# RWKV prompt preparation: the scaled-key, r·k and decayed-r products move from the pool engine to the vector engine, with the pool's waits and setup memsets regrouped

A Trainium2 kernel in raw Bass, reviewed for correctness before it was run.

## The reference

~~~python
import jax, jax.numpy as jnp
from jax import lax
import numpy as np
D_MODEL = 1024
BATCH = 1
SEQ = 1024
DEPTH = 2
DEC_BATCH = 8
DEC_SEQ = 1
PAST_LEN = 1024
PAGE_SIZE = 128
HEAD_DIM = 64
N_A_HEADS = 8
A_WIDTH = N_A_HEADS * HEAD_DIM
N_Q_HEADS = 8
N_KV_HEADS = 2
GQA_GROUP = N_Q_HEADS // N_KV_HEADS
B_WIDTH = N_Q_HEADS * HEAD_DIM
KV_WIDTH = N_KV_HEADS * HEAD_DIM
MIX_WIDTH = A_WIDTH + B_WIDTH
DECAY_LORA = 64
AAA_LORA = 64
GATE_LORA = 160
A_PROJ = 3 * A_WIDTH + DECAY_LORA + AAA_LORA + GATE_LORA
B_PROJ = B_WIDTH + 2 * KV_WIDTH
IN_PROJ = A_PROJ + B_PROJ
WINDOW = 128
BLOCK = WINDOW
WIN_BUF = min(WINDOW, PAST_LEN)
D_FF = -(-8 * D_MODEL // (3 * 256)) * 256
ROPE_THETA = 10000.0
NORM_EPS = 1e-5
LNX_EPS = 64e-5
ATTN_SCALE = HEAD_DIM ** -0.5
kernel_name = "hybrid_rwkv7_swa_sink_decoder_step"
F32 = jnp.float32
def rmsnorm(x, g):
    xf = x.astype(F32)
    y = xf * lax.rsqrt(jnp.mean(xf * xf, axis=-1, keepdims=True) + NORM_EPS)
    return (y * g.astype(F32)).astype(x.dtype)
def rope(x, positions):
    half = HEAD_DIM // 2
    inv = ROPE_THETA ** (-jnp.arange(half, dtype=F32) / half)
    ang = positions.astype(F32)[:, None] * inv[None, :]
    cos = jnp.cos(ang)[:, None, :]
    sin = jnp.sin(ang)[:, None, :]
    xf = x.astype(F32)
    x1, x2 = xf[..., :half], xf[..., half:]
    return jnp.concatenate([x1 * cos - x2 * sin, x2 * cos + x1 * sin], axis=-1).astype(x.dtype)
def sink_softmax(s, mask, sink):
    s = jnp.where(mask, s, -jnp.inf)
    m = jnp.maximum(jnp.max(s, axis=-1, keepdims=True), sink)
    p = jnp.exp(s - m)
    return p / (jnp.sum(p, axis=-1, keepdims=True) + jnp.exp(sink - m))
def rwkv7_scan(r, decay, k, v, a_, b_, S0):
    def step(S, inp):
        r_t, w_t, k_t, v_t, a_t, b_t = inp
        sa = jnp.einsum('bhij,bhj->bhi', S, a_t)
        S = S * w_t[:, :, None, :] + sa[..., None] * b_t[:, :, None, :] + v_t[..., None] * k_t[:, :, None, :]
        y = jnp.einsum('bhij,bhj->bhi', S, r_t)
        return S, y
    seq = tuple(jnp.swapaxes(t, 0, 1) for t in (r, decay, k, v, a_, b_))
    S, y = lax.scan(step, S0, seq)
    return jnp.swapaxes(y, 0, 1), S
def rwkv7_mix(pa, shift_prev, S0, W, l):
    Bn, T, _ = pa.shape
    prev = jnp.concatenate([shift_prev[:, None].astype(pa.dtype), pa[:, :-1]], axis=1)
    xs = pa + W['mu'][l] * (prev - pa)
    r, k, v, wlo, alo, glo = jnp.split(
        xs, [A_WIDTH, 2 * A_WIDTH, 3 * A_WIDTH, 3 * A_WIDTH + DECAY_LORA, 3 * A_WIDTH + DECAY_LORA + AAA_LORA], axis=-1)
    w = -jax.nn.softplus(-(W['w0'][l] + jnp.tanh(wlo) @ W['w_decay_up'][l]).astype(F32)) - 0.5
    decay = jnp.exp(-jnp.exp(w))
    a = jax.nn.sigmoid((W['a0'][l] + alo @ W['w_a_up'][l]).astype(F32))
    g = jax.nn.sigmoid(glo) @ W['w_g_up'][l]
    hs = lambda t: t.reshape(Bn, T, N_A_HEADS, HEAD_DIM)
    kk = hs((k * W['k_k'][l]).astype(F32))
    kk = kk / jnp.maximum(jnp.sqrt(jnp.sum(kk * kk, axis=-1, keepdims=True)), 1e-12)
    k_mod = k.astype(F32) * (1.0 + (a - 1.0) * W['k_a'][l].astype(F32))
    rh, kh, vh, ah, dh = hs(r.astype(F32)), hs(k_mod), hs(v.astype(F32)), hs(a), hs(decay)
    y, S = rwkv7_scan(rh, dh, kh, vh, -kk, kk * ah, S0.astype(F32))
    mean = jnp.mean(y, axis=-1, keepdims=True)
    var = jnp.mean(jnp.square(y - mean), axis=-1, keepdims=True)
    yn = ((y - mean) * lax.rsqrt(var + LNX_EPS)).reshape(Bn, T, A_WIDTH)
    yn = yn * W['lnx_g'][l].astype(F32) + W['lnx_b'][l].astype(F32)
    bonus = (jnp.sum(rh * kh * W['r_k'][l].astype(F32), axis=-1, keepdims=True) * vh).reshape(Bn, T, A_WIDTH)
    out = (yn + bonus) * g.astype(F32)
    return out.astype(pa.dtype), pa[:, -1], S
def swa_banded(q, k, v, sink):
    Bn, T = q.shape[0], q.shape[1]
    nb = T // BLOCK
    qb = q.reshape(Bn, nb, BLOCK, N_KV_HEADS, GQA_GROUP, HEAD_DIM)
    def band(t):
        tb = t.reshape(Bn, nb, BLOCK, N_KV_HEADS, HEAD_DIM)
        prev = jnp.concatenate([jnp.zeros_like(tb[:, :1]), tb[:, :-1]], axis=1)
        return jnp.concatenate([prev, tb], axis=2)
    kb, vb = band(k), band(v)
    s = jnp.einsum('bnqkgd,bnskd->bnkgqs', qb, kb).astype(F32) * ATTN_SCALE
    i = jnp.arange(BLOCK)
    j = jnp.arange(2 * BLOCK)
    n = jnp.arange(nb)
    diff = i[:, None] - j[None, :] + BLOCK
    kpos = n[:, None] * BLOCK - BLOCK + j[None, :]
    mask = ((diff >= 0) & (diff < WINDOW))[None] & (kpos >= 0)[:, None, :]
    mask = mask[None, :, None, None]
    p = sink_softmax(s, mask, sink[None, None, :, :, None, None])
    o = jnp.einsum('bnkgqs,bnskd->bnqkgd', p.astype(vb.dtype), vb)
    return o.reshape(Bn, T, B_WIDTH)
def swa_step(q, k, v, kbuf, vbuf, sink, positions):
    Bn, T = q.shape[0], q.shape[1]
    kc = jnp.concatenate([kbuf.astype(k.dtype), k], axis=1)
    vc = jnp.concatenate([vbuf.astype(v.dtype), v], axis=1)
    qg = q.reshape(Bn, T, N_KV_HEADS, GQA_GROUP, HEAD_DIM)
    s = jnp.einsum('btkgd,bskd->bkgts', qg, kc).astype(F32) * ATTN_SCALE
    kpos = positions[0] - WIN_BUF + jnp.arange(WIN_BUF + T)
    diff = positions[:, None] - kpos[None, :]
    mask = ((diff >= 0) & (diff < WINDOW))[None, None, None]
    p = sink_softmax(s, mask, sink[None, :, :, None, None])
    o = jnp.einsum('bkgts,bskd->btkgd', p.astype(vc.dtype), vc).reshape(Bn, T, B_WIDTH)
    return o, kc[:, -WIN_BUF:], vc[:, -WIN_BUF:]
def decoder_layer(x, l, positions, shift_prev, S0, kbuf, vbuf, W):
    Bn, T, _ = x.shape
    h = rmsnorm(x, W['attn_norm'][l])
    proj = h @ W['w_in'][l]
    pa, pb = proj[..., :A_PROJ], proj[..., A_PROJ:]
    ya, new_shift, S_new = rwkv7_mix(pa, shift_prev, S0, W, l)
    q = pb[..., :B_WIDTH].reshape(Bn, T, N_Q_HEADS, HEAD_DIM)
    k = pb[..., B_WIDTH:B_WIDTH + KV_WIDTH].reshape(Bn, T, N_KV_HEADS, HEAD_DIM)
    v = pb[..., B_WIDTH + KV_WIDTH:].reshape(Bn, T, N_KV_HEADS, HEAD_DIM)
    q = rope(q, positions)
    k = rope(k, positions)
    sink = W['sinks'][l].reshape(N_KV_HEADS, GQA_GROUP).astype(F32)
    if kbuf is None:
        yb = swa_banded(q, k, v, sink)
        new_k, new_v = k[:, T - WIN_BUF:], v[:, T - WIN_BUF:]
    else:
        yb, new_k, new_v = swa_step(q, k, v, kbuf, vbuf, sink, positions)
    mixed = jnp.concatenate([ya, yb.astype(ya.dtype)], axis=-1) @ W['w_out'][l]
    x = x + mixed
    h2 = rmsnorm(x, W['ffn_norm'][l])
    x = x + (jax.nn.silu(h2 @ W['w_gate'][l]) * (h2 @ W['w_up'][l])) @ W['w_down'][l]
    return x, new_shift, S_new, new_k, new_v
def setup_inputs(seed: int = 0) -> dict:
    key = jax.random.key(seed)
    ks = iter(jax.random.split(key, 32))
    nrm = lambda shape, scale: scale * jax.random.normal(next(ks), shape, F32)
    x_prompt = nrm((BATCH, SEQ, D_MODEL), 1.0)
    x_sample = nrm((DEC_BATCH, DEC_SEQ, D_MODEL), 1.0)
    state_rwkv = nrm((DEPTH, DEC_BATCH, N_A_HEADS, HEAD_DIM, HEAD_DIM), 0.2)
    state_shift = nrm((DEPTH, DEC_BATCH, A_PROJ), 1.0)
    cache_k_win = nrm((DEPTH, DEC_BATCH, WIN_BUF, N_KV_HEADS, HEAD_DIM), 1.0)
    cache_v_win = nrm((DEPTH, DEC_BATCH, WIN_BUF, N_KV_HEADS, HEAD_DIM), 1.0)
    attn_norm = 1.0 + nrm((DEPTH, D_MODEL), 0.02)
    w_in = nrm((DEPTH, D_MODEL, IN_PROJ), D_MODEL ** -0.5)
    mu = jax.random.uniform(next(ks), (DEPTH, A_PROJ), F32)
    w0 = jax.random.uniform(next(ks), (DEPTH, A_WIDTH), F32, -6.0, -0.5)
    w_decay_up = nrm((DEPTH, DECAY_LORA, A_WIDTH), 0.1 * DECAY_LORA ** -0.5)
    a0 = nrm((DEPTH, A_WIDTH), 0.1)
    w_a_up = nrm((DEPTH, AAA_LORA, A_WIDTH), 0.5 * AAA_LORA ** -0.5)
    w_g_up = nrm((DEPTH, GATE_LORA, A_WIDTH), GATE_LORA ** -0.5)
    k_k = 0.85 + nrm((DEPTH, A_WIDTH), 0.05)
    k_a = 1.0 + nrm((DEPTH, A_WIDTH), 0.05)
    r_k = nrm((DEPTH, N_A_HEADS, HEAD_DIM), 0.1)
    lnx_g = 1.0 + nrm((DEPTH, A_WIDTH), 0.02)
    lnx_b = nrm((DEPTH, A_WIDTH), 0.02)
    sinks = nrm((DEPTH, N_Q_HEADS), 0.5)
    w_out = nrm((DEPTH, MIX_WIDTH, D_MODEL), MIX_WIDTH ** -0.5)
    ffn_norm = 1.0 + nrm((DEPTH, D_MODEL), 0.02)
    w_gate = nrm((DEPTH, D_MODEL, D_FF), D_MODEL ** -0.5)
    w_up = nrm((DEPTH, D_MODEL, D_FF), D_MODEL ** -0.5)
    w_down = nrm((DEPTH, D_FF, D_MODEL), D_FF ** -0.5)
    final_norm = 1.0 + nrm((D_MODEL,), 0.02)
    return {"x_prompt": x_prompt, "x_sample": x_sample, "state_rwkv": state_rwkv, "state_shift": state_shift,
            "cache_k_win": cache_k_win, "cache_v_win": cache_v_win, "attn_norm": attn_norm, "w_in": w_in,
            "mu": mu, "w0": w0, "w_decay_up": w_decay_up, "a0": a0, "w_a_up": w_a_up, "w_g_up": w_g_up,
            "k_k": k_k, "k_a": k_a, "r_k": r_k, "lnx_g": lnx_g, "lnx_b": lnx_b, "sinks": sinks,
            "w_out": w_out, "ffn_norm": ffn_norm, "w_gate": w_gate, "w_up": w_up, "w_down": w_down,
            "final_norm": final_norm}
def reference(x_prompt, x_sample, state_rwkv, state_shift, cache_k_win, cache_v_win, attn_norm, w_in, mu, w0,
              w_decay_up, a0, w_a_up, w_g_up, k_k, k_a, r_k, lnx_g, lnx_b, sinks, w_out, ffn_norm, w_gate, w_up,
              w_down, final_norm):
    W = dict(attn_norm=attn_norm, w_in=w_in, mu=mu, w0=w0, w_decay_up=w_decay_up, a0=a0, w_a_up=w_a_up,
             w_g_up=w_g_up, k_k=k_k, k_a=k_a, r_k=r_k, lnx_g=lnx_g, lnx_b=lnx_b, sinks=sinks, w_out=w_out,
             ffn_norm=ffn_norm, w_gate=w_gate, w_up=w_up, w_down=w_down)
    Bp, Tp = x_prompt.shape[0], x_prompt.shape[1]
    Ts = x_sample.shape[1]
    pos_p = jnp.arange(Tp, dtype=jnp.int32)
    pos_s = PAST_LEN + jnp.arange(Ts, dtype=jnp.int32)
    xp, xs = x_prompt, x_sample
    p_S, p_sh, p_k, p_v = [], [], [], []
    s_S, s_sh, s_k, s_v = [], [], [], []
    for l in range(DEPTH):
        shift0 = jnp.zeros((Bp, A_PROJ), xp.dtype)
        S0 = jnp.zeros((Bp, N_A_HEADS, HEAD_DIM, HEAD_DIM), F32)
        xp, sh, S, kw, vw = decoder_layer(xp, l, pos_p, shift0, S0, None, None, W)
        p_S.append(S); p_sh.append(sh); p_k.append(kw); p_v.append(vw)
        xs, sh, S, kw, vw = decoder_layer(xs, l, pos_s, state_shift[l], state_rwkv[l], cache_k_win[l],
                                          cache_v_win[l], W)
        s_S.append(S); s_sh.append(sh); s_k.append(kw); s_v.append(vw)
    y_prompt = rmsnorm(xp, final_norm)
    y_sample = rmsnorm(xs, final_norm)
    return (y_prompt, y_sample, jnp.stack(p_S), jnp.stack(p_sh), jnp.stack(p_k), jnp.stack(p_v),
            jnp.stack(s_S), jnp.stack(s_sh), jnp.stack(s_k), jnp.stack(s_v))
_drawn_inputs = setup_inputs
def setup_inputs(seed=0):
    import zlib
    import numpy as np
    out = dict(_drawn_inputs(seed))
    spreads = {}
    factors = {'w_decay_up': 8.0,
     'lnx_g': 5.024,
     'lnx_b': 4.817,
     'sinks': 8.0,
     'ffn_norm': 2.679,
     'final_norm': 2.802}
    for name, (base, spread) in spreads.items():
        noise = np.random.default_rng([zlib.crc32(name.encode()), seed]).standard_normal(out[name].shape)
        drawn = base * np.exp(spread * noise) if base else spread * noise
        out[name] = __import__('jax').numpy.asarray(drawn.astype(out[name].dtype))
    for name, factor in factors.items():
        out[name] = (out[name] * factor).astype(out[name].dtype)
    return out
~~~

## The kernel before

This version passed the check below.

Parts that the change does not touch are left out, as marked.

~~~python
from contextlib import ExitStack, contextmanager
import numpy as np
import concourse.bass as bass
from concourse import mybir
F32 = mybir.dt.float32
F32R = mybir.dt.float32r
ALU = mybir.AluOpType
ACT = mybir.ActivationFunctionType
AX = mybir.AxisListType
L = 2
DM = 1024
KT = DM // 128
NP_, NS = 1024, 8
T = NP_ + NS
NC3, CW = 3, T // 3
HD = 64
NPAIR = 4
CH = 64
NCH = NP_ // CH
FF = 2816
NFF = FF // 128
NIN = 21
UL = NIN + KT + 3 * NFF
U = 1024
WIN = 128
NBLK = NP_ // WIN
CDEC = float(np.exp(-0.5))
SCALE = HD ** -0.5
EPS, LNX_EPS = 1e-5, 64e-5
ENGINES = ("tensor", "vector", "scalar", "pool")
CREDIT = 6000
PAR = {}
# ... lines 33 to 37 left out
NPAR = _at
CST = {}
# ... lines 40 to 43 left out
NCST = _at
CHUNK_CREDIT = 200
# ... lines 46 to 138 left out
BASE = 16512
END = 229344
HH, HL, PJ = 0, KT * T, 2 * KT * T
EX = PJ + NIN * T
TOTAL = (END - BASE) // 4
RING = TOTAL - 9 * U
FIXED = RING - NCST - 160
def program(nc, d, steps):
    with ExitStack() as ctx:
        fence = ctx.enter_context(nc.sbuf_tensor("fence", [128, (nc.sbuf_bytes_remaining - 64) // 4], F32))
# ... lines 149 to 160 left out
        bank = [ctx.enter_context(nc.psum_tensor(f"bank{i}", [128, 512], F32)) for i in range(8)]
# ... lines 162 to 201 left out
        QT = PJ + 15 * T
        nkk = at("neg_kk", 4 * T, HH)[:, :].rearrange("p (k t) -> p k t", k=4)
        yar = at("y_heads", 4 * T, HH)[:, :].rearrange("p (k t) -> p k t", k=4)
        bk = at("bk_heads", 8 * NP_, HL)[:, :].rearrange("p (k m t) -> p k m t", k=4, m=8)
        b_up = lambda o: bk[:, o, :, 64:192].rearrange("p m (q t) -> p m q t", q=2)
        k_up = lambda o: bk[:, o].rearrange("p m (w t) -> p m w t", w=4)[:, :, 0:4:3, :]
        bb = at("b_heads", 4 * T, EX)[:, :].rearrange("p (k t) -> p k t", k=4)
        ar_t = at("ar_heads", PJ - HH + 4 * T, HH)
        a_dn, r_dn = (lambda o, off=off: ar_t[:, off + T * o:off + T * o + T] for off in (0, PJ - HH))
        def ar_of(rows, o, n):
            v = ar_t[rows, T * o + CH * n:T * o + CH * n + CH]
            return bass.AP(v.tensor, v.offset, [v.ap[0], [PJ - HH, 2], [1, CH]])
        lw_t = at("w_log_decay", 4 * NCH * 65, QT)
        lw = lw_t[:, :].rearrange("p (k n t) -> p k n t", k=4, n=NCH)
        lw_flat = lw_t[:, :].rearrange("p (k m) -> p k m", k=4)
        at_ = [at("e_a_term0", T, RING + 7256), at("e_a_term1", T, QT + 4160)]
# ... lines 218 to 221 left out
        NX = at("c_NX", 4096, EX)[:, :].rearrange("p (f b s) -> p f b s", f=2, b=32)
# ... lines 223 to 227 left out
        e2_t = at("e_exp_up", 4 * NCH * 65, RING)
        e2 = e2_t[:, :].rearrange("p (k n t) -> p k n t", k=4, n=NCH)
        e2_flat = e2_t[:, :].rearrange("p (k m) -> p k m", k=4)
        wda = at("e_w_decay_a", 1024, RING + 4160)[:, :].rearrange("p (w n) -> p w n", w=2)
        smask = at("e_scan_mask", NCH * 65, RING + 5184)
        nrm = at("e_k_norm", T, RING + 6224)
        GM = [at(f"c_gram{q}", 1024, RING + 1024 * q)[:, :].rearrange("p (e k t) -> p e k t", e=2, k=4) for q in range(2)]
        BKT = at("c_BK_t", 512, RING + 2048)[:, :].rearrange("p (k t) -> p k t", k=4)
        AV = [at(f"c_SA_V{q}", 512, RING + 2560 + 512 * q)[:, :].rearrange("p (e k t) -> p e k t", e=2, k=4) for q in range(2)]
        SA0 = at("c_SA0", 256, RING + 3584)[:, :].rearrange("p (k t) -> p k t", k=4)
        St = [at(f"c_S{q}", 256, RING + 3840 + 256 * q)[:, :].rearrange("p (k t) -> p k t", k=4) for q in range(2)]
        elim = [at(f"c_N{f}", 1024, RING + 4608 + 2304 * f) for f in range(2)]
        inv = [at(f"c_T{f}", 1024, RING + 5632 + 2304 * f) for f in range(2)]
        prod = [at(f"c_NT{f}", 256, RING + 6656 + 2304 * f) for f in range(2)]
        lo, hi = slice(0, 64), slice(64, 128)
        HEAD = (lo, hi)
# ... lines 244 to 246 left out
        SD = sp("states", 2048)[:, :].rearrange("p (k b i) -> p k b i", k=4, b=8)
# ... lines 248 to 255 left out
        sem = lambda n: ctx.enter_context(nc.semaphore(n))
# ... lines 257 to 264 left out
        tensor_val, scalar_val, vector_val = (sem(n) for n in ("tensor_values", "scalar_values", "vector_values"))
        att_out, att_back = sem("att_out"), sem("att_back")
        sync_idle, tensor_idle, vector_idle, scalar_idle, pool_idle = (sem(n + "_idle") for n in ("sync", *ENGINES))
        raw_in = [sem(f"w_raw_in{s}") for s in range(3)]
        w_high = sem("w_high_ready")
        w_low = sem("w_low_ready")
        PER_SLOT = (32, 32, 31)
# ... lines 272 to 282 left out
        tk = lambda n: slice(n * CH, (n + 1) * CH)
        chunks = lambda v: v[:, 0:NP_].rearrange("p (m q t) -> p m q t", m=8, q=2)
        steps65 = lambda v: v.rearrange("p (m q) t -> p m q t", q=2)
        @block.sync
        def _(eng):
# ... lines 288 to 302 left out
            for l in e.layers(L):
# ... lines 304 to 324 left out
                eng.dma_start(row("o_pk"), kro[:, 0:128]).then_inc(k_out, e.load("k_out"))
                eng.dma_start(row("o_pv"), proj[:, 20, NP_ - WIN:NP_]).then_inc(k_out, e.load("k_out", "k_out"))
                eng.wait_ge(scalar_steps, e.at("v_new"))
                eng.dma_start(row("o_sk").rearrange("p (b t) -> p b t", b=8), Kw).then_inc(window_out, e.load("window_out"))
# ... lines 329 to 333 left out
                eng.dma_start(smask[:, :], d["smask"]).then_inc(lora_in, e.load("lora_in", "lora_in"))
                eng.dma_start(d["att_keep"].rearrange("p (k t) -> p k t", k=4), hl[:, 4:8, :].bitcast(F32)).then_inc(att_out, e.load("att_out", "att_out"))
                eng.wait_ge(vector_steps, e.at(f"S_new{NCH - 1}"))
                eng.dma_start(row("o_ps").rearrange("p (k t) -> p k t", k=4), St[0]).then_inc(state_out, e.load("state_out", "state_out"))
# ... lines 338 to 340 left out
                eng.dma_start(wg, row("wg").rearrange("p (w n) -> p w n", w=2)).then_inc(wg_in, e.load("wg_in", "wg_in"))
                eng.wait_ge(att_out, e.at("att_out"))
                eng.dma_start(att_low, d["att_keep"].rearrange("p (k t) -> p k t", k=4)).then_inc(att_back, e.load("att_back", "att_back"))
                eng.wait_ge(vector_steps, e.at("dec_y"))
# ... lines 345 to 369 left out
            for s in range(3):
                eng.wait_ge(raw_in[s], (L * PER_SLOT[s] + 2) * 16)
        @block.gpsimd
        def _(eng):
            e = Count(steps, "pool")
            eng.sem_inc(pool_steps, CREDIT)
            def fill_low(l, k, i=0, per=0):
                dl, kk = after(k)
                g = (l + dl) * UL + kk + i * per
                eng.wait_ge(w_high, g + 1)
                eng.tensor_tensor(wl[slot(kk)][:, :], raw[slot(kk)][:, :], wh[slot(kk)][:, :].bitcast(F32),
                                  ALU.subtract).then_inc(w_low, 1)
            for k in range(3):
                fill_low(0, k)
            for l in e.layers(L):
                with eng.Fori(0, 5) as i, e.rounds("wa", 5, i):
                    for j in range(3):
                        fill_low(l, 3 + j, i, 3)
                for k in range(18, NIN):
                    fill_low(l, k)
                eng.wait_ge(tensor_steps, e.at("win_last"))
                eng.sem_inc(pool_idle, 1)
                for v in (kd[:, :, 0:WIN], vp[0], vp[1], bdq):
                    eng.memset(v, 0.0).then_inc(pool_steps, e.step())
                eng.memset(stat[:, :], 0.0).then_inc(pool_steps, e.step("att_zero"))
                eng.wait_ge(scalar_steps, e.at("att_high_dec"))
                eng.wait_ge(vector_steps, e.at("att_low_dec"))
                eng.wait_ge(k_out, e.at("k_out"))
                eng.sem_inc(pool_idle, 1)
                eng.memset(lw[:, :, :, 0], 0.0).then_inc(pool_steps, e.step("lw_zero"))
                eng.wait_ge(window_out, e.at("window_out"))
                for o in range(4):
                    eng.tensor_tensor(ksq[:, o, :], proj[:, 4 + o, :], proj[:, 4 + o, :], ALU.mult).then_inc(pool_steps, e.step(f"ksq{o}"))
                eng.wait_ge(att_out, e.at("att_out"))
                for o in range(4):
                    if o == 3:
                        eng.wait_ge(vector_steps, e.at("b3"))
                        eng.wait_ge(tensor_steps, e.at("kk_spread3"))
                        for f in range(2):
                            eng.memset(inv[f][:, :], 0.0).then_inc(pool_steps, e.step())
                        eng.wait_ge(pool_steps, e.mine())
                        for f in range(2):
                            eng.memset(inv[f][:, 0:1024:33], 1.0).then_inc(pool_steps, e.step(f"unit{f}"))
                    eng.wait_ge(vector_steps, e.at(f"kmod{o}"))
                    eng.wait_ge(scalar_steps, e.at(f"exp_up{o}"))
                    eng.tensor_tensor(k_up(o), chunks(proj[:, 4 + o, :]), steps65(e2[:, o, :, 1:65]), ALU.mult).then_inc(pool_steps, e.step(f"k_up{o}"))
                    eng.wait_ge(pool_steps, e.mine())
                    eng.tensor_tensor(proj[:, 4 + o, 0:NP_], proj[:, o, 0:NP_], proj[:, 4 + o, 0:NP_], ALU.mult).then_inc(pool_steps, e.step(f"rk{o}"))
                    eng.wait_ge(pool_steps, e.mine())
                    eng.wait_ge(scalar_steps, e.at(f"exp_down{o}"))
                    eng.tensor_tensor(chunks(r_dn(o)), chunks(proj[:, o, :]), steps65(lw[:, o, :, 1:65]), ALU.mult).then_inc(pool_steps, e.step(f"r_down{o}"))
                eng.wait_ge(shift_out, e.at("shift_out"))
                eng.tensor_copy(pend, lw[:, :, :, 64]).then_inc(pool_steps, e.step("p_end"))
                eng.wait_ge(vector_steps, e.at("ab3"))
                eng.memset(St[0], 0.0).then_inc(pool_steps, e.step("S_zero"))
                for h in range(2):
                    eng.wait_ge(pool_steps, e.mine())
                    eng.memset(Tt[64 * h + 32:64 * h + 64, :, :, :, 0:32], 0.0).then_inc(pool_steps, e.step("T12_zero" if h else None))
                eng.wait_ge(pool_steps, e.mine())
                eng.wait_ge(att_back, e.at("att_back"))
                eng.sem_inc(pool_idle, 1)
                eng.tensor_copy(hl[:, 4:8, :], att_low).then_inc(pool_steps, e.step("att_low_back"))
                with eng.Fori(0, NC3) as c, e.rounds("fin", NC3, c):
                    seg = bass.ds(c * CW, CW)
                    for o in range(4):
                        eng.wait_ge(scalar_steps, e.at(f"fin_high{o}"))
                        eng.sem_inc(pool_idle, 1)
                        eng.tensor_tensor(hl[:, o, seg], fyc[o][:, :], hh[:, o, seg].bitcast(F32), ALU.subtract).then_inc(pool_steps, e.step(f"fin_low{o}"))
                    e.also("fin_low3_all")
                for k in range(NIN, NIN + KT + 3):
                    fill_low(l, k)
                with eng.Fori(0, NFF // 2) as i, e.rounds("ff", NFF // 2, i):
                    for j in range(6):
                        fill_low(l, NIN + KT + 3 + j, i, 6)
        @block.scalar
        def _(eng):
            e = Count(steps, "scalar")
            eng.sem_inc(scalar_steps, CREDIT)
            eng.sem_inc(scalar_att, CHUNK_CREDIT)
            att = Chunk(steps, "scalar_att")
            eng.sem_inc(scalar_val, CHUNK_CREDIT)
            val = Chunk(steps, "scalar_val")
            eng.sem_inc(scalar_soft, CHUNK_CREDIT)
            soft = Chunk(steps, "scalar_soft")
            a = eng.activation
            def fill_high(l, k, i=0, per=0, used=None):
# ... lines 456 to 484 left out
            for l in e.layers(L):
# ... lines 486 to 488 left out
                with eng.Fori(0, 5) as i, e.rounds("wa", 5, i):
                    for j in range(3):
# ... lines 491 to 495 left out
                        eng.copy(raw9[:, bass.ds(3 * i + j, 1), :].rearrange("p a t -> p (a t)"),
                                        proj[:, bass.ds(3 * i + j, 1), NP_ - 1:T].rearrange("p a t -> p (a t)")).then_inc(scalar_steps, e.step("raw9_last" if j == 2 else f"raw9_{j}"))
                        fill_high(l, 3 + j, i, 3, f"wa_mm{j}2")
                for k in range(15, NIN):
# ... lines 500 to 504 left out
                for g in range(2):
                    eng.wait_ge(vector_steps, e.at("kd_last"))
                    eng.copy(kro[64 * g:64 * g + 64, :], kd[64 * g:64 * g + 64, g, NP_:NP_ + 136]).then_inc(scalar_steps, e.step(f"k_tail{g}"))
                eng.wait_ge(scalar_steps, e.mine())
                eng.wait_ge(window_in, e.at("window_in"))
                eng.copy(Kw[:, :, 127], kro[:, 128:136]).then_inc(scalar_steps, e.step("k_new"))
                eng.copy(Vw[:, :, 127], proj[:, 20, NP_:T]).then_inc(scalar_steps, e.step("v_new"))
                eng.wait_ge(pool_steps, e.at("att_zero"))
                eng.wait_ge(vector_steps, e.at("rq_last"))
# ... lines 514 to 573 left out
                eng.wait_ge(tensor_steps, e.at("d_place"))
                eng.copy(hh[:, 4:8, NP_:T], bank[0][:, 0:32].rearrange("p (k t) -> p k t", k=4)).then_inc(scalar_steps, e.step("att_high_dec"))
                eng.wait_ge(vector_steps, e.at("edge_put"))
                a(proj[0:64, 12, :], proj[0:64, 12, :], ACT.Tanh).then_inc(scalar_steps, e.step("tanh"))
# ... lines 578 to 581 left out
                def lora(o):
                    eng.wait_ge(tensor_steps, e.at(f"lora{o}"))
                    for q in range(2):
                        a(lw[:, o, 8 * q:8 * q + 8, 1:65], bank[q][:, :].rearrange("p (n t) -> p n t", n=8),
                                 ACT.Sigmoid, bias=pc("w0", o)).then_inc(scalar_steps, e.step(f"lw{o}{q}"))
                    for q in range(2):
                        a(bb[:, o, 512 * q:512 * q + 512], bank[3 + q][:, :], ACT.Sigmoid, bias=pc("a0", o)).then_inc(scalar_steps, e.step(f"a{o}{q}"))
                    a(lwd[:, o, :], bank[2][:, 0:8], ACT.Sigmoid, bias=pc("w0", o)).then_inc(scalar_steps, e.step())
                    a(bb[:, o, NP_:T], bank[2][:, 8:16], ACT.Sigmoid, bias=pc("a0", o)).then_inc(scalar_steps, e.step(f"lora_ev{o}"))
                    if o > 1:
                        eng.wait_ge(vector_steps, e.at(f"kmod{o - 2}"))
                    eng.wait_ge(scalar_steps, e.mine())
                    a(at_[o % 2][:, :], bb[:, o, :], ACT.Identity, bias=omka[:, o:o + 1], scale=pc("k_a", o)).then_inc(scalar_steps, e.step(f"a_term{o}"))
# ... lines 595 to 602 left out
                for o in range(4):
                    eng.wait_ge(vector_steps, e.at(f"log_sum{o}"))
                    a(e2_flat[:, o, :], lw_flat[:, o, :], ACT.Exp, scale=CDEC).then_inc(scalar_steps, e.step(f"exp_up{o}"))
                    eng.wait_ge(scalar_steps, e.mine())
                    a(lw_flat[:, o, :], lw_flat[:, o, :], ACT.Exp, scale=-CDEC).then_inc(scalar_steps, e.step(f"exp_down{o}"))
                a(wdec, lwd, ACT.Exp, scale=-CDEC).then_inc(scalar_steps, e.step("wdec"))
                eng.wait_ge(vector_steps, e.at("b_dec"))
# ... lines 610 to 710 left out
        def _(eng):
# ... lines 712 to 738 left out
            for l in e.layers(L):
# ... lines 740 to 743 left out
                with eng.Fori(0, 5) as i, e.rounds("wa", 5, i):
                    for j in range(3):
# ... lines 746 to 749 left out
                        else:
                            eng.wait_ge(vector_steps, e.at("shifted2", back=1))
                        tt(dif[:, 0:NP_ - 1], tile(0, NP_ - 1), tile(1, NP_), ALU.subtract).then_inc(vector_steps, e.step())
                        eng.wait_ge(vector_steps, e.mine())
                        stt(tile(1, NP_), dif[:, 0:NP_ - 1], par[:, bass.ds(3 * i + (PAR["mu"] + j), 1)], tile(1, NP_),
                                   ALU.mult, ALU.add).then_inc(vector_steps, e.step(f"shifted{j}"))
                mu = par[:, PAR["mu"]:PAR["mu"] + 15]
# ... lines 757 to 763 left out
                eng.wait_ge(vector_steps, e.mine())
                tt(proj[:, 0:15, NP_:T], raw9[:, :, 1:9], edge, ALU.add).then_inc(vector_steps, e.step("edge_put"))
                eng.wait_ge(rope_in, e.at("rope_in"))
                eng.sem_inc(vector_idle, 1)
# ... lines 768 to 776 left out
                for g in range(2):
                    for c in range(NC3):
                        kt = kd[:, g, WIN + c * CW:WIN + (c + 1) * CW]
                        eng.wait_ge(tensor_steps, e.at(f"rk{g}{c}"))
                        eng.wait_ge(vector_steps, e.mine())
                        tt(rt[:, c, :], bank[3 + c][:, 0:CW], sin[:, cs(c)], ALU.mult).then_inc(vector_steps, e.step())
# ... lines 783 to 862 left out
                eng.wait_ge(scalar_steps, e.at("att_high_dec"))
                tt(hl[:, 4:8, NP_:T], bank[0][:, 0:32].rearrange("p (k t) -> p k t", k=4), hh[:, 4:8, NP_:T].bitcast(F32),
                          ALU.subtract).then_inc(vector_steps, e.step("att_low_dec"))
                heads = c_("heads").rearrange("p (k h) -> p k h", k=4)
# ... lines 867 to 873 left out
                def log_sum(o):
                    eng.wait_ge(scalar_steps, e.at(f"lw{o}1"))
                    eng.wait_ge(pool_steps, e.at("lw_zero"))
                    eng.wait_ge(lora_in, e.at("lora_in"))
                    eng.tensor_tensor_scan(lw_flat[:, o, :], smask[:, :], lw_flat[:, o, :], 0.0, ALU.mult, ALU.add).then_inc(vector_steps, e.step(f"log_sum{o}"))
                def scaled(o):
                    eng.wait_ge(scalar_steps, e.at(f"exp_down{o}"))
                    tt(chunks(a_dn(o)), chunks(nkk[:, o, :]), steps65(lw[:, o, :, 0:64]), ALU.mult).then_inc(vector_steps, e.step())
                    eng.wait_ge(att_out, e.at("att_out"))
                    tt(b_up(o), chunks(bb[:, o, :]), steps65(e2[:, o, :, 1:65]), ALU.mult).then_inc(vector_steps, e.step(f"ab{o}"))
                log_sum(0)
                log_sum(1)
                for c in range(NC3):
                    eng.wait_ge(scalar_steps, e.at(f"knorm{c}"))
                    ts(nrm[0:8, cs(c)], nrm[0:8, cs(c)], 1e-12, None, ALU.max).then_inc(vector_steps, e.step())
                    eng.wait_ge(vector_steps, e.mine())
                    eng.reciprocal(nrm[0:8, cs(c)], nrm[0:8, cs(c)]).then_inc(vector_steps, e.step(f"kk_recip{c}"))
                for o in range(4):
                    kt = proj[:, 4 + o, :]
                    for c in range(NC3):
                        eng.wait_ge(tensor_steps, e.at(f"kk_spread{o}"))
                        stt(nkk[:, o, cs(c)], bank[5 + c][:, 0:CW], negkk[:, o:o + 1], kt[:, cs(c)], ALU.mult, ALU.mult).then_inc(vector_steps, e.step(f"nkk{o}" if c == 2 else None))
                    if o > 1:
                        log_sum(o)
                    eng.wait_ge(scalar_steps, e.at(f"a_term{o}"))
                    eng.wait_ge(pool_steps, e.at(f"ksq{o}"))
                    eng.wait_ge(vector_steps, e.at(f"nkk{o}"))
                    tt(kt, kt, at_[o % 2][:, :], ALU.mult).then_inc(vector_steps, e.step(f"kmod{o}"))
                    stt(bb[:, o, :], nkk[:, o, :], -1.0, bb[:, o, :], ALU.mult, ALU.mult).then_inc(vector_steps, e.step(f"b{o}"))
                    if o:
                        scaled(o - 1)
                eng.wait_ge(vector_steps, e.at("b3"))
                scaled(3)
                eng.tensor_copy(bdec, bb[:, :, NP_:T]).then_inc(vector_steps, e.step("b_dec"))
                eng.wait_ge(tensor_steps, e.at("X03"))
                eng.wait_ge(vector_steps, e.mine())
                eng.tensor_copy(NX[hi, 0, 24:32, :], bank[7][hi, :].rearrange("p (n s) -> p n s", n=8)).then_inc(vector_steps, e.step("X_ev031"))
                eng.wait_ge(vector_steps, e.mine())
                block_rows = lambda h, w: slice(64 * h + 32 * w, 64 * h + 32 * w + 32)
                def blocks_in(f, h, w):
                    r = block_rows(h, w)
                    eng.transpose(elim[f][r, :].rearrange("p (s t) -> p s t", s=32),
                                  NX[r, f, :, 32 * w:32 * w + 32].rearrange("p b s -> p s b")).then_inc(vector_steps, e.step(f"N_in{f}{h}{w}"))
                def eliminate(f, first, last):
                    N, W = elim[f], inv[f][:, :].rearrange("p (t s) -> p t s", t=32)
                    for j in range(first, last):
                        left, done = 31 - j, j + 1
                        pr = prod[f][:, 0:left * done].rearrange("p (t s) -> p t s", t=left)
                        eng.wait_ge(vector_steps, e.mine() if j > first else e.at(f"N_in{f}11") if j == 0 else e.at(f"gone{f}_{j - 1}"))
                        tt(pr, bcast(N[:, 32 * j + j + 1:32 * j + 32], 2, done), bcast(W[:, j, 0:done], 1, left), ALU.mult).then_inc(vector_steps, e.step())
                        eng.wait_ge(vector_steps, e.mine())
                        tt(W[:, j + 1:32, 0:done], W[:, j + 1:32, 0:done], pr, ALU.add).then_inc(vector_steps, e.step(f"gone{f}_{j}"))
                def blocks_out(f, h, w):
                    r = block_rows(h, w)
                    eng.transpose(Tt[r, f, :, :, 32 * w:32 * w + 32].rearrange("p k n t -> p t (k n)"),
                                  inv[f][r, :].rearrange("p (t s) -> p t s", t=32)).then_inc(vector_steps, e.step(f"T_out{f}{h}{w}"))
                def corner_out(f, h):
                    r = block_rows(h, 0)
                    eng.transpose(T11[r, f].rearrange("p b s -> p s b"),
                                  inv[f][r, :].rearrange("p (t s) -> p s t", t=32)).then_inc(vector_steps, e.step(f"T11_out{f}{h}"))
                for o in range(4):
                    eng.wait_ge(scalar_steps, e.at(f"X_ev0{o}{int(o < 3)}"))
                for h in range(2):
                    for w in range(2):
                        blocks_in(0, h, w)
                eng.wait_ge(pool_steps, e.at("unit1"))
                eliminate(0, 0, 31)
                eng.wait_ge(vector_steps, e.mine())
# ... lines 942 to 955 left out
                FIRST = (0, 0, 5, 8, 13, 16, 21, 24, 29, 31)
# ... lines 957 to 993 left out
                with eng.Fori(0, 2) as i, e.rounds("dp", 2, i):
                    col = lambda v: bcast(v.rearrange("p a t -> p (a t)"), 2, 64)
                    tile = lambda t, q: col(t[:, bass.ds(i * 2 + q, 1), NP_:T])
                    S = [SD[:, bass.ds(i * 2 + j, 1)].rearrange("p a b i -> p (a b) i") for j in range(2)]
                    banked = lambda b: bank[b][:, :].rearrange("p (b i) -> p b i", b=8)
# ... lines 999 to 1021 left out
                    for j in range(2):
                        eng.wait_ge(vector_steps, e.at(f"dp_y_of{j}"))
                        eng.sem_inc(vector_idle, 1)
                        eng.tensor_reduce(yar[:, bass.ds(i * 2 + j, 1), NP_:T].rearrange("p a t -> p (a t)"), t3[j], AX.X, ALU.add).then_inc(vector_steps, e.step(f"dec_y{j}"))
                    e.also("dec_y")
                eng.wait_ge(vector_steps, e.mine())
                tt(proj[:, 4:8, NP_:T], proj[:, 4:8, NP_:T], proj[:, 0:4, NP_:T], ALU.mult).then_inc(vector_steps, e.step())
                for o in range(4):
                    ts(rkd[:, o, :], bdones, pc("r_k", o), None, ALU.mult).then_inc(vector_steps, e.step("rk_dec" if o == 3 else None))
# ... lines 1031 to 1080 left out
        def _(eng):
# ... lines 1082 to 1088 left out
            def norm(p):
                for c in range(NC3):
# ... lines 1091 to 1095 left out
                    last.then_inc(tensor_steps, e.step(f"{p}{c}_ss"))
            def unit(k, i=0, per=0):
                eng.wait_ge(w_low, layer[0] * UL + k + i * per + 1)
                return slot(k)
# ... lines 1100 to 1110 left out
            for l in e.layers(L):
                layer[0] = l
                norm("n1")
                with eng.Fori(0, 5) as i, e.rounds("wa", 5, i):
                    for j in range(3):
                        s = unit(j, i, 3)
                        for c in range(NC3):
                            if j == 0:
# ... lines 1119 to 1124 left out
                for k in range(15, NIN):
                    s = unit(k)
                    for c in range(NC3):
                        eng.wait_ge(scalar_steps, e.at(f"wb_ev{k - 1}{c}" if k > 15 else f"wa_ev2{c}"))
# ... lines 1129 to 1139 left out
                for g in range(2):
                    for c in range(NC3):
                        if g:
                            eng.wait_ge(vector_steps, e.at(f"kd0{c}"))
                        mm(bank[c][:, 0:CW], dup[:, 128 * g:128 * g + 128], proj[:, 19, cs(c)], start=True, stop=True)
                        mm(bank[3 + c][:, 0:CW], rdup[:, 128 * g:128 * g + 128], proj[:, 19, cs(c)], start=True, stop=True).then_inc(tensor_steps, e.step(f"rk{g}{c}"))
                eng.wait_ge(vector_steps, e.at("kd_last"))
                eng.wait_ge(pool_steps, e.at("att_zero"))
# ... lines 1148 to 1213 left out
                for h in range(8):
                    s2 = 2 * (h % 2) + h // 4
                    last = mm(bank[1][:, 8 * h:8 * h + 8], sel[:, 128 * s2:128 * s2 + 128], proj[:, 15 + h // 2, NP_:T],
                              start=True, stop=True)
                last.then_inc(tensor_steps, e.step("d_qz"))
# ... lines 1219 to 1250 left out
                def lora(o):
# ... lines 1252 to 1257 left out
                    for w in range(2):
                        last = mm(bank[2][:, 8 * w:8 * w + 8], wda[:, w, oc], proj[:, 12, NP_:T], start=True, stop=True)
                    last.then_inc(tensor_steps, e.step(f"lora{o}"))
                def spread(o):
# ... lines 1262 to 1322 left out
                    eng.wait_ge(vector_steps, e.at(f"gram{n}"))
                    eng.wait_ge(scalar_steps, e.at(f"v_ev{n}"))
                    if n:
                        eng.wait_ge(scalar_steps, e.at(f"sa0_{n - 1}_1"))
                        eng.wait_ge(tensor_steps, e.at(f"y{n - 1}"))
                    kh = k_rows[n % 2]
                    for h in range(2):
                        for o in range(4):
                            last = mm(bank[4 + h][HEAD[h], 64 * o:64 * o + 64], GM[n % 2][kh, h, o, 0:64], AV[n % 2][kh, h, o, :],
                               start=(o == 0), stop=False, skip_group_check=True)
                    last.then_inc(tensor_steps, e.step(f"s0_{n}"))
                def corner(n, h, w):
                    f, b = n // 8, n % 8
                    left, right = slice(64 * h, 64 * h + 32), slice(64 * h + 32, 64 * h + 64)
                    if w == 0:
                        eng.wait_ge(vector_steps, e.at(f"T_out{f}{h}1"))
                        if n:
                            eng.wait_ge(scalar_steps, e.at(f"t21_ev{n - 1}_{h}"))
                        if n == 0 or n == 8:
                            for o in range(4):
                                eng.wait_ge(scalar_steps, e.at(f"X_ev{f}{o}{int((f, o) != (0, 3))}"))
                        for o in range(4):
                            last = mm(bank[7][left, 256 + 32 * o:288 + 32 * o], NX[right, f, 8 * o + b, 0:32], Tt[right, f, o, b, 32:64], start=True, stop=True)
                        last.then_inc(tensor_steps, e.step(f"z{n}_{h}"))
                    else:
                        eng.wait_ge(vector_steps, e.at(f"T11_out{f}{h}"))
                        eng.wait_ge(scalar_steps, e.at(f"z_ev{n}_{h}"))
                        for o in range(4):
                            last = mm(bank[7][left, 384 + 32 * o:416 + 32 * o], T11[left, f, 8 * o + b, :], Zs[left, n % 2, 32 * o:32 * o + 32],
                                      start=True, stop=True)
                        last.then_inc(tensor_steps, e.step(f"t21_{n}_{h}"))
                for o in range(4):
                    eng.wait_ge(scalar_steps, e.at(f"X_ev1{o}1"))
                eng.wait_ge(pool_steps, e.at("r_down3"))
                grams(0)
                corner(0, 0, 0)
                keys(0)
                corner(0, 1, 0)
                values(0)
                corner(0, 0, 1)
                from_values(0)
                corner(0, 1, 1)
                eng.wait_ge(pool_steps, e.at("T12_zero"))
                eng.wait_ge(pool_steps, e.at("S_zero"))
                corner(1, 0, 0)
                corner(1, 1, 0)
                for n in range(NCH):
                    q, more, bh = n % 2, n + 1 < NCH, b_rows[n % 2]
                    if n:
                        eng.wait_ge(vector_steps, e.at(f"S_new{n - 1}"))
                    eng.wait_ge(tensor_steps, e.at(f"s0_{n}"))
                    for o in range(4):
                        for h in range(2):
                            last = mm(bank[4 + h][HEAD[h], 64 * o:64 * o + 64], a_dn(o)[HEAD[h], tk(n)], St[q][HEAD[h], o, :],
                                      start=False, stop=True, skip_group_check=True)
                    last.then_inc(tensor_steps, e.step(f"s1_{n}"))
                    if more:
                        grams(n + 1)
                    for h in range(2):
                        eng.wait_ge(scalar_steps, e.at(f"sa0_{n}_{h}"))
                        if n % 8 == 0:
                            eng.wait_ge(vector_steps, e.at(f"T_out{n // 8}{h}0"))
                        eng.wait_ge(scalar_steps, e.at(f"t21_ev{n}_{h}"))
                        for o in range(4):
                            last = mm(bank[6 + h][bh, 64 * o:64 * o + 64], Tt[HEAD[h], n // 8, o, n % 8, :], SA0[HEAD[h], o, :], start=True, stop=True)
                        last.then_inc(tensor_steps, e.step(f"s2_{n}_{h}"))
                    if more:
# ... lines 1390 to 1402 left out
                    for o in range(4):
                        for h in range(2):
                            mm(bank[5 - h][HEAD[h], 64 * o:64 * o + 64], St[q][HEAD[h], o, :], r_dn(o)[HEAD[h], tk(n)], start=True, stop=False)
                        for h in range(2):
                            last = mm(bank[5 - h][HEAD[h], 64 * o:64 * o + 64], AV[q][:, h, o, :], GM[q][:, h, o, 64:128], start=False, stop=True)
# ... lines 1408 to 1451 left out
                for k in range(KT):
                    s = unit(NIN + k)
                    for c in range(NC3):
                        if k:
# ... lines 1456 to 1459 left out
                with eng.Fori(0, NFF // 2) as i, e.rounds("ff", NFF // 2, i):
                    for j in range(2):
                        for w, n in ((0, "g"), (1, "u")):
                            s = unit(NIN + KT + 2 * j + w, i, 6)
                            for c in range(NC3):
                                prev = "sil" if n == "g" else "mid"
# ... lines 1466 to 1471 left out
                                tile(s, bank[3 * w + c][:, 0:CW], c).then_inc(tensor_steps, e.step(f"ff_{n}{j}{c}"))
                    s = [unit(NIN + KT + 4 + j, i, 6) for j in range(2)]
                    for c in range(NC3):
                        eng.wait_ge(vector_steps, e.at(f"ff_low1{c}"))
# ... lines 1476 to 1484 left out
def _consts():
    C = np.zeros((128, NCST), np.float32)
# ... lines 1487 to 1501 left out
    put("spread", spread)
    inv = (10000.0 ** (-np.arange(32) / 32)).astype(np.float32)
    pos = np.concatenate([np.arange(NP_), np.full(NS, 1024)]).astype(np.float32)
    ang = (pos[None, :] * inv[r % 32][:, None]).astype(np.float32)
    rope = np.concatenate([np.cos(ang), np.sin(ang)], 1).astype(np.float32)
    rot = np.zeros((128, 128), np.float32)
# ... lines 1508 to 1513 left out
    S = np.zeros((2, 2, 128, 128), np.float32)
# ... lines 1515 to 1535 left out
def _lay_out(i):
    A = {k: np.asarray(v) for k, v in i.items()}
# ... lines 1538 to 1572 left out
_OUT = {"o_y": (128, KT * T), "o_ps": (L, 128, 256), "o_shift": (L, 128, 135), "o_pk": (L, 128, 128), "o_pv": (L, 128, 128),
        "o_ss": (L, 128, 2048), "o_sk": (L, 128, 1024), "o_sv": (L, 128, 1024)}
def _declare(nc, arrays):
    d = {n: nc.dram_tensor(n, a.shape, F32, kind="ExternalInput").ap() for n, a in arrays.items()}
    for n, s in _OUT.items():
        d[n] = nc.dram_tensor(n, s, F32, kind="ExternalOutput").ap()
    d["x_keep"] = nc.dram_tensor("x_keep", (128, KT * T), F32).ap()
    d["att_keep"] = nc.dram_tensor("att_keep", (128, 4 * T), F32).ap()
# ... lines 1581 to 1604 left out
~~~

## The change

For each of the four head pairs, three elementwise products (`k_up`, `rk`, `r_down`) ran on the pool engine, which is slow for two-input work. They now run on the vector engine after the last `scaled(3)` and `b_dec`. The pool keeps the identity setup of `inv`, the `pend` copy and the zero fills, with an explicit wait on `exp_down3`. The tensor engine now waits for `r_down3` on `vector_steps` before the first gram.

~~~diff
--- before.py
+++ after.py
@@ -399,27 +399,17 @@
                 eng.memset(lw[:, :, :, 0], 0.0).then_inc(pool_steps, e.step("lw_zero"))
                 eng.wait_ge(window_out, e.at("window_out"))
                 for o in range(4):
                     eng.tensor_tensor(ksq[:, o, :], proj[:, 4 + o, :], proj[:, 4 + o, :], ALU.mult).then_inc(pool_steps, e.step(f"ksq{o}"))
-                eng.wait_ge(att_out, e.at("att_out"))
-                for o in range(4):
-                    if o == 3:
-                        eng.wait_ge(vector_steps, e.at("b3"))
-                        eng.wait_ge(tensor_steps, e.at("kk_spread3"))
-                        for f in range(2):
-                            eng.memset(inv[f][:, :], 0.0).then_inc(pool_steps, e.step())
-                        eng.wait_ge(pool_steps, e.mine())
-                        for f in range(2):
-                            eng.memset(inv[f][:, 0:1024:33], 1.0).then_inc(pool_steps, e.step(f"unit{f}"))
-                    eng.wait_ge(vector_steps, e.at(f"kmod{o}"))
-                    eng.wait_ge(scalar_steps, e.at(f"exp_up{o}"))
-                    eng.tensor_tensor(k_up(o), chunks(proj[:, 4 + o, :]), steps65(e2[:, o, :, 1:65]), ALU.mult).then_inc(pool_steps, e.step(f"k_up{o}"))
-                    eng.wait_ge(pool_steps, e.mine())
-                    eng.tensor_tensor(proj[:, 4 + o, 0:NP_], proj[:, o, 0:NP_], proj[:, 4 + o, 0:NP_], ALU.mult).then_inc(pool_steps, e.step(f"rk{o}"))
-                    eng.wait_ge(pool_steps, e.mine())
-                    eng.wait_ge(scalar_steps, e.at(f"exp_down{o}"))
-                    eng.tensor_tensor(chunks(r_dn(o)), chunks(proj[:, o, :]), steps65(lw[:, o, :, 1:65]), ALU.mult).then_inc(pool_steps, e.step(f"r_down{o}"))
+                eng.wait_ge(vector_steps, e.at("b3"))
+                eng.wait_ge(tensor_steps, e.at("kk_spread3"))
+                for f in range(2):
+                    eng.memset(inv[f][:, :], 0.0).then_inc(pool_steps, e.step())
+                eng.wait_ge(pool_steps, e.mine())
+                for f in range(2):
+                    eng.memset(inv[f][:, 0:1024:33], 1.0).then_inc(pool_steps, e.step(f"unit{f}"))
                 eng.wait_ge(shift_out, e.at("shift_out"))
+                eng.wait_ge(scalar_steps, e.at("exp_down3"))
                 eng.tensor_copy(pend, lw[:, :, :, 64]).then_inc(pool_steps, e.step("p_end"))
                 eng.wait_ge(vector_steps, e.at("ab3"))
                 eng.memset(St[0], 0.0).then_inc(pool_steps, e.step("S_zero"))
                 for h in range(2):
@@ -904,8 +894,14 @@
                         scaled(o - 1)
                 eng.wait_ge(vector_steps, e.at("b3"))
                 scaled(3)
                 eng.tensor_copy(bdec, bb[:, :, NP_:T]).then_inc(vector_steps, e.step("b_dec"))
+                for o in range(4):
+                    tt(k_up(o), chunks(proj[:, 4 + o, :]), steps65(e2[:, o, :, 1:65]), ALU.mult).then_inc(vector_steps, e.step(f"k_up{o}"))
+                    eng.wait_ge(vector_steps, e.mine())
+                    tt(proj[:, 4 + o, 0:NP_], proj[:, o, 0:NP_], proj[:, 4 + o, 0:NP_], ALU.mult).then_inc(vector_steps, e.step(f"rk{o}"))
+                    eng.wait_ge(vector_steps, e.mine())
+                    tt(chunks(r_dn(o)), chunks(proj[:, o, :]), steps65(lw[:, o, :, 1:65]), ALU.mult).then_inc(vector_steps, e.step(f"r_down{o}"))
                 eng.wait_ge(tensor_steps, e.at("X03"))
                 eng.wait_ge(vector_steps, e.mine())
                 eng.tensor_copy(NX[hi, 0, 24:32, :], bank[7][hi, :].rearrange("p (n s) -> p n s", n=8)).then_inc(vector_steps, e.step("X_ev031"))
                 eng.wait_ge(vector_steps, e.mine())
@@ -1352,9 +1348,9 @@
                                       start=True, stop=True)
                         last.then_inc(tensor_steps, e.step(f"t21_{n}_{h}"))
                 for o in range(4):
                     eng.wait_ge(scalar_steps, e.at(f"X_ev1{o}1"))
-                eng.wait_ge(pool_steps, e.at("r_down3"))
+                eng.wait_ge(vector_steps, e.at("r_down3"))
                 grams(0)
                 corner(0, 0, 0)
                 keys(0)
                 corner(0, 1, 0)
~~~

## The check

The check is the build for the chip, then a run in the instruction-level simulator with its race detector on. The run must end, and the outputs must be finite and agree with the reference within bounds. The ways it can end:

A. it passes
B. a data race: two accesses to the same memory (SBUF, PSUM or DRAM) that nothing orders, a PSUM bank conflict among them
C. a semaphore race: a wait that different increments can meet, or an increment or clear that is not ordered with a wait and can change what the wait sees
D. deadlock or hang: instructions wait on each other for ever, whether the build finds the cycle, the simulator stops, or the run times out
E. NaN or inf turns up in an output or on the way
F. wrong values: finite, but they differ from the reference by more than the check allows
G. a read of memory that was never written or still holds another tile's data, or an access out of bounds
H. the build refuses the kernel: no space, an operand or instruction that the hardware rules do not allow, or a check of the builder such as low-precision accumulation
I. the chip stops the program with an error

## The review, before the run

**Inputs of the moved products.** `k_up(o)` reads `proj[:, 4 + o]` and `e2[:, o]`. The wait on `b3` covers `kmod3`. `scaled(3)` waits `exp_down3`, and the scalar engine issues that after `exp_up3`. Both inputs are ready.

**In-place order.** `r_dn(o)` starts at `PJ + T*o`, so it is `proj[:, o]` itself. `rk` must read r before `r_down` overwrites it, and `k_up` must read k before `rk` overwrites that. A wait on `e.mine()` stands between each pair. Safe.

**Destination of `k_up`.** `bk` lies over `hl`, whose upper half goes out by DMA under `att_out`. `scaled` waits `att_out` on the same engine beforehand. `b_up` takes columns 64:192 of each 256 and `k_up` takes the first and last 64, so they are disjoint.

**Consumers.** The tensor engine's gate before `grams(0)` now reads `eng.wait_ge(vector_steps, e.at("r_down3"))`. The name and semaphore agree, and this covers all earlier vector products. A stale `pool_steps` wait on one of these names in an omitted line would be a count error; none is visible.

**`inv` memsets.** They cover RING+5632..6656 and RING+7936..8960, over `smask`, `nrm` and `at_[0]`. The waits on `b3` and `kk_spread3` remain and cover the visible readers.

**`pend`.** It reads `lw[:, :, :, 64]` and has the new `exp_down3` wait. The vector's `r_down` also only reads `lw`. Safe.

**Cycles.** The pool waits on `b3`, `kk_spread3` and `ab3`, all issued before the vector needs `unit1`. X03 does not visibly depend on the moved products. No deadlock found.

**`S_zero`, the place to trust least.** The pool still does this:

`eng.wait_ge(vector_steps, e.at("ab3"))`
`eng.memset(St[0], 0.0)`

- `St[0]` is `at("c_S0", 256, RING + 3840)`, columns RING+3840..4096.
- `e2_t` is `at("e_exp_up", 4 * NCH * 65, RING)`, 4160 columns from RING.
- Pair 3 of `e2` runs RING+3120..4160, with chunk n at 3120+65n. `St[0]` therefore lies over chunks 11 to 15 of `e2[:, 3]` (3835 to 4160).

Before the change two things protected those bytes. `ab3` meant the vector's `b_up(3)` had read `e2`. The other reader, `k_up(3)`, was an earlier pool instruction, followed by `eng.wait_ge(pool_steps, e.mine())`.

Now `k_up(3)` is a vector instruction issued after `ab3`. It follows `b_dec` and the nine products for o = 0..2. The pool passes its wait at `ab3` and may write zeros into `e2[:, 3]` while those run.

No pool wait implies `k_up3`: `b3`, `kk_spread3`, `shift_out`, `exp_down3` and `ab3` all come before it. The vector waits on nothing from the pool between `ab3` and `k_up(3)`.

The read of `e2[:, 3, 11:16, 1:65]` and the write of `St[0]` are therefore unordered in every layer. On plausible timing the memset lands first and zeroes the scaled keys of pair 3's last chunks. The detector should report the unordered pair before any output is compared.

The `Tt` zero fill after it has the same weak gate. If `Tt` overlies `lw`, it would also race with `r_down`, but its address is not shown. Waiting for `r_down3` instead of `ab3` would close both.

**Numerics.** These are the same fp32 products on another engine. No concern.

Chances: A 3%, B 88%, C 1%, D 3%, E 1%, F 3%, G 0.5%, H 0.5%, I 0%.

Forecast: B

## The result

The version failed with a data race.

~~~text
RaceCondition: Single-core race (core 0)
READ(w_log_decay_105) without proper synchronization with prior op WRITE(c_Tt_108) which is Pool instruction #43, but this READ is only synchronized with Pool instructions through #36.
Prior Instruction I-606 :  PL Memset wait:S[pool_steps]>=6016 out=[dt.float32@c_Tt_108_set+131072:[[4096, 32], [64, 64], [1, 32]]] mode=Const constant=0  update:S[pool_steps]++1
Current Instruction I-4408 : DVE TensorTensor wait:S[vector_steps]>=6197 out=[dt.float32@ar_heads_104_set+16512:[[20640, 128], [1, 1024]]] in=[dt.float32@proj_51_set:[[21672, 128], [1, 1024]], dt.float32@w_log_decay_105_set+1:[[4160, 128], [65, 16], [1, 64]]] op=AluOpType.mult  update:S[vector_steps]++1
~~~

## The repair

A later version passed the same check. Against the failing version:

~~~diff
--- before.py
+++ after.py
@@ -404,19 +404,19 @@
                 eng.wait_ge(tensor_steps, e.at("kk_spread3"))
                 for f in range(2):
                     eng.memset(inv[f][:, :], 0.0).then_inc(pool_steps, e.step())
                 eng.wait_ge(pool_steps, e.mine())
                 for f in range(2):
                     eng.memset(inv[f][:, 0:1024:33], 1.0).then_inc(pool_steps, e.step(f"unit{f}"))
                 eng.wait_ge(shift_out, e.at("shift_out"))
                 eng.wait_ge(scalar_steps, e.at("exp_down3"))
                 eng.tensor_copy(pend, lw[:, :, :, 64]).then_inc(pool_steps, e.step("p_end"))
-                eng.wait_ge(vector_steps, e.at("ab3"))
+                eng.wait_ge(vector_steps, e.at("r_down3"))
                 eng.memset(St[0], 0.0).then_inc(pool_steps, e.step("S_zero"))
                 for h in range(2):
                     eng.wait_ge(pool_steps, e.mine())
                     eng.memset(Tt[64 * h + 32:64 * h + 64, :, :, :, 0:32], 0.0).then_inc(pool_steps, e.step("T12_zero" if h else None))
                 eng.wait_ge(pool_steps, e.mine())
                 eng.wait_ge(att_back, e.at("att_back"))
                 eng.sem_inc(pool_idle, 1)
                 eng.tensor_copy(hl[:, 4:8, :], att_low).then_inc(pool_steps, e.step("att_low_back"))
                 with eng.Fori(0, NC3) as c, e.rounds("fin", NC3, c):
~~~

## Why

**The fault.** The change moved the `k_up` reads of `e2` and the `r_down` reads of `lw` from the pool engine to the vector engine. It left the gate in front of two pool zero fills unchanged:

`eng.wait_ge(vector_steps, e.at("ab3"))`
`eng.memset(St[0], 0.0)...`
`eng.memset(Tt[64 * h + 32:64 * h + 64, :, :, :, 0:32], 0.0)...`

`ab3` is the step of the last instruction of `scaled(3)`. In the vector's code the order is `scaled(3)`, `b_dec`, then the new loop with `k_up`, `rk` and `r_down` for each pair. The gate can therefore open before any of the twelve moved products. The vector waits on nothing from the pool in that loop.

Before the change `k_up(3)` and `r_down(3)` were earlier pool instructions. `eng.wait_ge(pool_steps, e.mine())` stood after each `k_up` and ahead of each `Tt` memset, so the pool's own order and waits supplied the protection that `ab3` alone did not.

**Reading the message.** The reader's output starts at `ar_heads` + 16512, which is `PJ - HH` = 2 · 8 · 1032. Its inputs start at `proj` + 0 and `w_log_decay` + 1. That is `r_down` for o = 0, the third product of the new loop.

The writer starts at element 131072 = 32 · 4096, so it covers partitions 32 to 63. That is the `Tt` memset for h = 0.

Its wait of 6016 can be counted in the first layer from the credit of 6000:
- five memsets up to `att_zero`, then `lw_zero`: 6
- `ksq0` to `ksq3`: 10
- two `inv` clears and two `unit` fills: 14
- `p_end` and `S_zero`: 16

Counting back from #43 past six pool operations (`S_zero`, `p_end`, four `inv` fills: #42 to #37) gives #36 = `ksq3`. The vector's last wait on the pool before the loop is `eng.wait_ge(pool_steps, e.at(f"ksq{o}"))` with o = 3. This fits "only synchronized with Pool instructions through #36". The count assumes that waits are not numbered.

The memset appears as the prior operation, so in this run it came before `r_down0` read `lw`.

**The second pair.** `St[0]` lies at RING+3840 to 4096, inside pair 3 of `e2` (RING+3120 to 4160). `k_up(3)` reads `e2[:, 3]` and is the tenth product of the loop. The same gate leaves it unordered with the `St[0]` memset. The run stopped at the third product, so this pair was never reported.

**The repair.** One line changes, from `e.at("ab3")` to `e.at("r_down3")`. `r_down3` is the last moved product. Each `rk` and `r_down` waits on the vector's own earlier steps, so its count implies `k_up3`, every `r_down` and `ab3`. The `St[0]` and `Tt` memsets then follow these readers of the bytes they overwrite. This is a real ordering and not a silenced check, and the repaired version passed.

No cycle arises. The vector's next visible pool wait is `unit1`, which the pool issues before this gate.

The `exp_down3` wait before `pend`, the regrouped `inv` fills and the tensor engine's wait on `r_down3` are unchanged by the repair.

**Not settled.** The definition of `Tt` is left out, so its overlap with `lw` rests on the tool's message. Whether the outputs would have been wrong in this run is not known, since it stopped at the detector.

## On a chip

Yes: the two engines share no order here except the semaphores, so the pool can zero parts of `lw` and `e2` before the vector reads them, and the products of those bytes would then be wrong. This rests on the code and on the Trainium skill's page "Trainium Architecture — The Big Picture", which says engines run in parallel and that unsynchronised access to the same memory is a real hazard; not run on a chip.

## The review in hindsight

The review was right on the letter and on the line. The deciding step was to ask what `ab3` still guarantees once `k_up(3)` is a vector instruction issued after it, and to check that no pool wait reaches past it.

The pair it led with, `St[0]` against `e2[:, 3]`, is not the one the tool printed. It named the printed pair, `Tt` against `lw`, as conditional, because the address of `Tt` is not shown. If the fills land early and `Tt` overlaps pair 0 of `lw`, vector order says which comes first: `r_down0` is the third product and `k_up3` the tenth.

One number is slightly off. The review gave the overlap as `e2[:, 3, 11:16, 1:65]`. Chunk 15 starts at 3120 + 975 = 4095 and `St[0]` ends at 4096, so only element 0 of that chunk is covered, and `k_up` does not read it. The read columns that collide are in chunks 11 to 14. The conclusion does not change.

## What to carry to other kernels

When an instruction moves to another engine, list every later instruction on the old engine that relied on following it in program order, and make sure that a wait that covers the new engine's step stands ahead of each one. Look first at fills and clears that reuse the same bytes under another name, since their existing waits may cover only some of the readers. Check whether a wait on the last reader in the other engine's order also covers the earlier ones; here `r_down3` in place of `ab3` does, because all of them raise `vector_steps` and each `r_down` waits on the steps before it.
